# A change to a kernel

A Trainium2 kernel in Tile. Each change is traced through the code before it is run; then its result is given, and at the end why.

## The inputs

From the reference program:

~~~python
D_MODEL = 1024
BATCH = 1
SEQ = 256
DEPTH = 2
EPS = 1e-6
NEG_INF = -1e30
HEAD_DIM = 64
ATT_HEADS = 8
ATT_WIDTH = ATT_HEADS * HEAD_DIM
MOBA_BLOCK = 256
MOBA_TOPK = 3
MOBA_Q_CHUNK = 32
ROPE_THETA = 10000.0
CONV_WIDTH = 256
CONV_GROUPS = 4
CONV_KERNEL = 31
GLA_HEADS = 4
GLA_DK = 64
GLA_DV = 64
GLA_KWIDTH = GLA_HEADS * GLA_DK
GLA_VWIDTH = GLA_HEADS * GLA_DV
GLA_GATE_RANK = 16
GLA_TAU = 16.0
GLA_CHUNK = 64
MIX_WIDTH = ATT_WIDTH + CONV_WIDTH + GLA_VWIDTH
IN_WIDTH = 3 * ATT_WIDTH + 2 * CONV_WIDTH + 2 * GLA_KWIDTH + 2 * GLA_VWIDTH + GLA_GATE_RANK
D_FF = 2816
FFN_RES = 0.5
N_MOD = 9
CHUNK = 64
N_MEM = 256
Q_BLOCK = 128
NORM_EPS = 1e-6
NEG_INF_2 = -1e30
A_HEADS = 4
A_DK = 128
A_DV = 128
A_QK = A_HEADS * A_DK
A_V = A_HEADS * A_DV
SHORT_CONV = 4
B_WIDTH = 512
B_BLOCKS = 8
B_BLOCK_DIM = B_WIDTH // B_BLOCKS
B_CONV = 4
LRU_C = 8.0
C_HEADS = 4
C_DK = 64
C_DV = 2 * C_DK
D_HEADS = 4
Q_LORA = 256
KV_LORA = 128
D_NOPE = 64
D_ROPE = 32
D_DV = 128
X_HEADS = 4
def setup_inputs(seed=0):
    out = dict(first_inputs(seed))
    for name, value in second_inputs(seed + 1).items():
        if name != "x":
            out[name + "_2"] = value
    return out
def setup_inputs(seed=0):
    import zlib
    import numpy as np
    out = dict(_drawn_inputs(seed))
    spreads = {}
    factors = {'ffn1_norm': 4.182,
     'mix_norm': 3.017,
     'q_norm': 8.0,
     'k_norm': 8.0,
     'conv_b': 7.437,
     'conv_norm_g': 5.67,
     'conv_norm_b': 8.0,
     'gla_gate_b': 7.625,
     'gla_out_norm': 7.562,
     'ffn2_norm': 4.762,
     'norm_mix_2': 5.161,
     'norm_x_2': 8.0,
     'norm_mem_2': 8.0,
     'x_q_norm_2': 8.0,
     'x_k_norm_2': 8.0,
     'norm_ffn_2': 5.277,
     'ev_o_norm_2': 8.0,
     'ev_conv_b_b_2': 2.903,
     'ev_gate_a_b_2': 8.0,
     'ev_gate_x_b_2': 8.0,
     'od_c_q_norm_2': 8.0,
     'od_c_k_norm_2': 8.0,
     'od_lam_q1_2': 64.0,
     'od_lam_k1_2': 64.0,
     'od_c_sub_norm_2': 64.0,
     'od_q_lat_norm_2': 8.0,
     'od_kv_lat_norm_2': 8.0,
     'od_d_q_norm_2': 21.365,
     'od_d_k_norm_2': 8.0,
     'od_lam_q2_2': 3.559,
     'od_lam_k2_2': 3.521}
    for name, (base, spread) in spreads.items():
        noise = np.random.default_rng([zlib.crc32(name.encode()), seed]).standard_normal(out[name].shape)
        drawn = base * np.exp(spread * noise) if base else spread * noise
        out[name] = __import__('jax').numpy.asarray(drawn.astype(out[name].dtype))
    for name, factor in factors.items():
        out[name] = (out[name] * factor).astype(out[name].dtype)
    return out
~~~

## The kernel

This version passes the check below. Parts that the changes do not touch are left out, as marked.

~~~python
import math
from collections import defaultdict
from contextlib import ExitStack, contextmanager
import numpy as np
import concourse.bass as bass
import concourse.tile as tile
from concourse import mybir
F32 = mybir.dt.float32
F32R = mybir.dt.float32r
BF16 = mybir.dt.bfloat16
I32 = mybir.dt.int32
AF = mybir.ActivationFunctionType
ALU = mybir.AluOpType
AX = mybir.AxisListType
PSUM = bass.MemoryType.PSUM
P = 128
S = 256
D = 1024
NK = D // P
FF = 2816
NF = FF // P
PIECE = 8
PPT = 1
EPS = 1e-6
NEG = -1e30
EXPS, SILUS, GELUS = 6, 18, 11
TABLE_SETS = {AF.Exp: EXPS, AF.Ln: EXPS, AF.Silu: SILUS, AF.Tanh: SILUS, AF.Sin: SILUS, AF.Gelu_apprx_tanh: GELUS}
N_TILES = 550
GRAIN = 3
BANKS = {"pj": 4, "sc": 2, "ms": 2}
def _ceil(a, b):
    return -(-a // b)
def _fm(a):
    return a.reshape(-1, P).T
def _two(a):
    return np.tile(a, 2).reshape(P, 1)
def _rows(a):
    return np.tile(a.reshape(1, -1), (P, 1))
def _taps(a):
    t, c = a.shape
    return a.T.reshape(c // P, P, t).transpose(1, 0, 2).reshape(P, -1)
def _col96(a):
    out = np.zeros((P, 1), a.dtype)
    out[:96, 0] = a
    return out
COLS = (
# ... lines 47 to 63 left out
COL_AT = {}
# ... lines 65 to 68 left out
N_COLS = _at
# ... lines 70 to 116 left out
CONSTS = _constants()
def _pack_block(inp, desc, out):
    if desc is None:
        return
    name, layer, row, pieces = desc
    w = inp[name][layer]
    for to, frm, width in pieces:
        out[:, to : to + width] = w[row : row + P, frm : frm + width]
class Thread:
    def __init__(self, gen):
        self.gen, self.done, self.value = gen, False, None
    def step(self):
        try:
            next(self.gen)
        except StopIteration as e:
            self.done, self.value = True, e.value
        return self.done
class Kernel:
    def __init__(self, ctx, tc, aps):
# ... lines 136 to 140 left out
        pool = lambda name, bufs, **kw: ctx.enter_context(tc.tile_pool(name=name, bufs=bufs, **kw))
# ... lines 142 to 155 left out
    def t(self, pool, shape, dtype, tag, bufs=None):
        self.uid += 1
        kw = {} if bufs is None else {"bufs": bufs}
        return pool.tile(shape, dtype, tag=tag, name=f"{tag}_{self.uid}", **kw)
    def w(self, tag, shape=(P, S), dtype=F32, bufs=None):
        if bufs is None:
            bufs = 2
            if tuple(shape) == (P, S) and dtype == F32:
                tag, bufs = "s", self.shorts
        return self.t(self.ph, list(shape), dtype, tag, bufs)
    def spare(self, i):
        return self.t(self.hm, [P, S], F32, f"m{'hl'[i // 8]}{i % 8}")
    def bank(self, tag="ms"):
        self.live[tag] += 1
        return self.t(self.pps, [P, 512], F32, tag, BANKS[tag])
    def free(self, n=1, tag="pj"):
        self.live[tag] -= n
    def room(self, n=1, tag="pj"):
        for _ in range(200):
            if self.live[tag] + n <= BANKS[tag]:
                break
            yield
    @contextmanager
    def phase(self, name, shorts=14):
        old = self.ph
        self.live = dict.fromkeys(BANKS, 0)
        self.shorts = shorts
        with self.tc.tile_pool(name=name, bufs=1, reuse_waits="tile") as p:
            self.ph = p
            yield
        self.ph = old
    def col(self, name, i=0, n=None):
        at, width = COL_AT[name]
        return self.cols[:, at + i : at + (width if n is None else i + n)]
    def const(self, name):
        return self.cst[name]
    def load_consts(self, group, pool, dtype=None):
        values, at = CONSTS[group]
        c = self.t(pool, list(values.shape), F32, "c_" + group, 1)
        self.nc.sync.dma_start(c, self.aps["consts_" + group])
        if dtype is not None:
            b = self.t(self.cp, list(values.shape), dtype, "b_" + group)
            self.nc.vector.tensor_copy(b, c)
            c = b
        return {k: c[:, a : a + n] for k, (a, n) in at.items()}
    def order_after(self, ins, names):
        dep = mybir.DependencyInfo(mybir.DependencyClass.NoSync, mybir.DependencyReason.DATA)
        for n in names:
            self.tc.add_manual_dep(ins, n, dep, reason="table set")
    def tables(self, which):
        if which == self.table_set:
            return
        nc = self.nc
        load = mybir.InstLoadActFuncSet(name=nc.get_next_instruction_name(), act_func_set_id=which, ins=[], outs=[])
        nc.scalar.add_instruction(load)
        self.order_after(load, self.table_users or ([self.table_load] if self.table_load else []))
        self.table_set, self.table_load, self.table_users = which, load.name, []
    def act(self, out, in_, func, **kw):
        assert TABLE_SETS[func] == self.table_set, (func, self.table_set)
        ins = self.nc.scalar.activation(out, in_, func, **kw).ins
        self.order_after(ins, [self.table_load])
        self.table_users.append(ins.name)
    def hold(self, which):
        while self.table_set != which or self.switching:
            yield
        self.holds += 1
    def release(self):
        self.holds -= 1
    def switch(self, which):
        self.switching = True
        while self.holds:
            yield
        self.switching = False
        self.tables(which)
    def setup(self):
        nc, cp = self.nc, self.cp
        self.cols = self.t(cp, [P, N_COLS], F32, "cols")
        nc.sync.dma_start(self.cols, self.aps["cols"])
        self.eps = self.t(cp, [P, 1], F32, "eps")
        nc.vector.memset(self.eps, EPS)
        self.ones = self.t(cp, [P, P], F32, "ones")
        nc.vector.memset(self.ones, 1.0)
    def load_fm(self, name, pool, tag, bufs=None):
        out = []
        for k in range(NK):
            x = self.t(pool, [P, S], F32, f"{tag}{k}", bufs)
            self.nc.sync.dma_start(x, self.aps[name][k * P : (k + 1) * P])
            out.append(x)
        return out
    def _piece(self):
        nc = self.nc
        q = self.npiece % PPT
        if q == 0:
            assert self.npiece // PPT < N_TILES
            self.raw = self.t(self.rawp, [P, PPT, PIECE * P], F32, "raw")
            nc.sync.dma_start(self.raw, self.aps["wstream"][self.npiece // PPT].rearrange("p (a b) -> p a b", a=PPT))
        wh = self.t(self.wp, [P, PIECE * P], F32R, "wh")
        wl = self.t(self.wp, [P, PIECE * P], F32R, "wl")
        src = self.raw[:, q, :]
        a = nc.scalar.activation(wh, src, AF.Copy).ins
        b = nc.vector.tensor_tensor(wl, src, wh, op=ALU.subtract).ins
        if self.pins:
            self.order_after(a, self.pins[:1])
            self.order_after(b, self.pins[1:])
        self.npiece += 1
        self.ready.append((wh, wl))
    def block(self, name, layer, row, col, n=1):
        if self.nblk % PIECE + n > PIECE:
            pad = PIECE - self.nblk % PIECE
            self.order += [None] * pad
            self.nblk += pad
        i = self.nblk
        while self.npiece * PIECE < min(i + n + 2 * PIECE, N_TILES * PPT * PIECE):
            self._piece()
        for j in range(n):
            self.order.append((name, layer, row, ((0, col + j * P, P),) if isinstance(col, int) else col))
        self.nblk += n
        wh, wl = self.ready[i // PIECE]
        o = (i % PIECE) * P
        return wh[:, o : o + n * P], wl[:, o : o + n * P]
    def mm(self, out, lhsT, rhs, start=True, stop=True):
        self.nc.tensor.matmul(out, lhsT, rhs, start=start, stop=stop, skip_group_check=True)
    def mm3(self, out, a, b, start, stop):
        self.mm(out, a[0], b[0], start, False)
        self.mm(out, a[0], b[1], False, False) if a[0].shape[1] == P else self.mm(out, a[1], b[0], False, False)
        self.mm(out, a[1], b[0], False, stop) if a[0].shape[1] == P else self.mm(out, a[0], b[1], False, stop)
    def split(self, src, tag, bufs=2, pool=None):
        hi = self.t(pool or self.ph, [P, S], F32R, tag + "h", bufs)
        lo = self.t(pool or self.ph, [P, S], F32R, tag + "l", bufs)
        self.nc.scalar.activation(hi, src, AF.Copy)
        self.mark = self.nc.vector.tensor_tensor(lo, src, hi, op=ALU.subtract).ins.name
        return hi, lo
    def split_h(self, src, k):
        hi = self.t(self.xs, [P, S], F32R, f"xh{k}")
        lo = self.t(self.xs, [P, S], F32R, f"xl{k}")
        self.nc.scalar.activation(hi, src, AF.Copy)
        self.nc.vector.tensor_tensor(lo, src, hi, op=ALU.subtract)
        return hi, lo
    def weave(self, main):
        self.threads = []
        m = Thread(main)
        while not m.done or self.threads:
            if not m.done:
                m.step()
            for t in list(self.threads):
                if t.step():
                    self.threads.remove(t)
        return m.value
    def start(self, gen):
        t = Thread(gen)
        self.threads.append(t)
        return t
    def join(self, *threads):
        while not all(t.done for t in threads):
            yield
    def g_proj(self, h, name, layer, col, nk=NK, tag="pj"):
        if tag == "pj":
            yield from self.room()
        ps = self.bank(tag)[:, :S]
        for k in range(nk):
            self.mm3(ps, self.block(name, layer, k * P, col), h[k], k == 0, k == nk - 1)
            if k % GRAIN == GRAIN - 1:
                yield
        return ps
    def proj(self, *args, **kw):
        return self.whole(self.g_proj(*args, **kw))
    def whole(self, g):
        while True:
            try:
                next(g)
            except StopIteration as e:
                return e.value
    def g_proj_tok(self, h, name, layer, col, n, nk=NK):
        yield from self.room(2)
        ps = [self.bank("pj")[:, : n * P] for _ in range(2)]
        for k in range(nk):
            wh, wl = self.block(name, layer, k * P, col, n)
            for t in range(2):
                xh, xl = (a[:, t * P : (t + 1) * P] for a in h[k])
                self.mm(ps[t], xh, wh, k == 0, False)
                self.mm(ps[t], xh, wl, False, False)
                self.mm(ps[t], xl, wh, False, k == nk - 1)
                if n == 4 or t:
                    yield
        return ps
    def square(self, x, k):
        nc = self.nc
        sq = self.t(self.np, [P, S], F32, "sq", 3)
        nc.scalar.activation(sq, x, AF.Square)
        if 0 < k < NK - 2:
            s = self.t(self.np, [P, S], F32, "sqa", 2)
            nc.vector.tensor_tensor(s, self.sqs.pop(), sq, op=ALU.add)
            sq = s
        self.sqs.append(sq)
    def stats(self, out=None, units=0):
        nc = self.nc
        ps = self.bank()[:, :S]
        for n, sq in enumerate(self.sqs):
            self.mm(ps, self.ones, sq, n == 0, n == 2)
        self.sqs = []
        for _ in range(units):
            next(self.filler, None)
        self.rs = self.t(self.np, [P, S], F32, "rs", 1) if out is None else out
        self.act(self.rs, ps, AF.Ln, bias=self.eps, scale=1.0 / D)
        self.act(self.rs, self.rs, AF.Exp, scale=-0.5)
        self.pins = (self.table_users[-1],)
    def normed(self, x, k, gain, shift=None, rs=None, pool=None, tag="x"):
        nc = self.nc
        u = self.t(self.np, [P, S], F32, "u", 2)
# ... lines 365 to 389 left out
    def g_rstd(self, srcs, ones, scale, parts=slice(0, P)):
        nc = self.nc
        sqs = []
        for src, rows in srcs:
# ... lines 394 to 399 left out
        for n, sq in enumerate(sqs):
            self.mm(ss[parts], ones, sq[parts], n == 0, n == len(sqs) - 1)
        yield
        r = self.w("rs")
# ... lines 404 to 408 left out
    def g_rms2(self, srcs, gains, ones, scale, free=0):
        nc = self.nc
        sqs = []
        for src in srcs:
            sq = self.w("rsq")
            nc.scalar.activation(sq, src, AF.Square)
            sqs.append(sq)
        yield from self.hold(EXPS)
        yield
        ss = self.bank()
        for n, sq in enumerate(sqs):
            self.mm(ss[:, n * S : (n + 1) * S], ones, sq, n == 0, True)
        yield
        r = self.w("rs2", (P, 2 * S))
        self.act(r, ss, AF.Ln, bias=self.eps, scale=scale)
        self.act(r, r, AF.Exp, scale=-0.5)
        self.release()
        yield
        out = []
        for n, (src, gain) in enumerate(zip(srcs, gains)):
            o = self.w("rms")
            nc.vector.scalar_tensor_tensor(o, src, gain, r[:, n * S : (n + 1) * S], op0=ALU.mult, op1=ALU.mult)
            out.append(o)
        self.free(free)
        return out
    def g_rms(self, ps, ones, scale, gain, parts=slice(0, P), free=0):
        r = yield from self.g_rstd([(ps, parts)], ones, scale, parts)
        out = self.w("rms")
        self.nc.vector.scalar_tensor_tensor(out[parts], ps, gain, r[parts], op0=ALU.mult, op1=ALU.mult)
        self.free(free)
        return out
    def residual(self, ps, x, f, gate):
        y = x[f]
        if gate is None:
            self.nc.vector.tensor_tensor(y, ps, x[f], op=ALU.add)
        else:
            self.nc.vector.scalar_tensor_tensor(y, ps, gate[:, f : f + 1], x[f], op0=ALU.mult, op1=ALU.add)
        if not self.last:
            self.square(y, f)
        return y
    def accumulators(self):
        b = [self.bank("pj") for _ in range(4)]
        return [b[f % 4][:, (f // 4) * S : (f // 4 + 1) * S] for f in range(NK)]
    def g_out(self, o, order, name, layer, x, gate=None, units=0):
        get = lambda k: o[k].value if isinstance(o[k], Thread) else o[k]
        early, late = order[:-1], order[-1]
        acc, todo, fresh = [None] * 4, [[] for _ in range(4)], set(range(4))
        def add(b):
            if acc[b] is None:
                acc[b] = self.bank("pj")
            for k in todo[b]:
                for half in range(2):
                    self.mm3(acc[b][:, half * S : (half + 1) * S], self.block(name, layer, k * P, (b + 4 * half) * P), get(k),
                             b in fresh, False)
                    fresh.discard(b)
            todo[b] = []
        for k in early:
            if isinstance(o[k], Thread):
                yield from self.join(o[k])
            for b in range(4):
                todo[b].append(k)
                if acc[b] is not None or self.live["pj"] < BANKS["pj"]:
                    add(b)
                    yield
        for b in range(4):
            if acc[b] is None:
                yield from self.room()
                add(b)
        if isinstance(o[late], Thread):
            yield from self.join(o[late])
        for half in range(2):
            for b in range(4):
                f = b + 4 * half
                out = acc[b][:, half * S : (half + 1) * S]
                self.mm3(out, self.block(name, layer, late * P, f * P), get(late), False, True)
                self.residual(out, x, f, gate)
        self.stats(units=units)
        return x
    def ffn(self, x, wi, wo, layer, gain, shift=None, gate=None, between=None, units=0, last=False):
        nc = self.nc
        with self.phase(f"ffn{self.uid}"):
            acc, hs = None, []
            for j in range(NF):
                if j == 0:
                    h, (pa, pb) = self.whole(self.g_first(x, gain, shift, [(wi, layer, 0), (wi, layer, FF)]))
                    self.tables(SILUS)
                else:
                    pa = self.proj(h, wi, layer, j * P, tag="sc")
                    pb = self.proj(h, wi, layer, FF + j * P, tag="ms")
                sa = self.w("sa")
                self.act(sa, pa, AF.Silu)
                m = self.w("m")
                nc.vector.tensor_tensor(m, pb, sa, op=ALU.mult)
                hs.append(self.split(m, "hs", 4))
                if between is not None:
                    between(j)
                if acc is None:
                    self.live["pj"] = 0
                    acc = self.accumulators()
                if 0 < j:
                    for f in range(NK):
                        self.mm3(acc[f], self.block(wo, layer, (j - 1) * P, f * P), hs[j - 1], j == 1 and f < 4, False)
            self.tables(EXPS)
            self.last = last
            for f in range(NK):
                self.mm3(acc[f], self.block(wo, layer, (NF - 1) * P, f * P), hs[-1], False, True)
                self.residual(acc[f], x, f, gate)
            if not last:
                self.stats(units=units)
        return x
    def ada_tile(self, layer, t):
        nc = self.nc
        raw = self.t(self.adaraw, [P, D], F32, "adaraw", self.ada_bufs)
        nc.sync.dma_start(raw, self.aps["adastream"][layer * 72 + t])
        ins = nc.vector.scalar_tensor_tensor(raw, raw, 1.0, self.cact, op0=ALU.mult, op1=ALU.mult,
                                             accum_out=self.mod[layer][t // 8][:, t % 8 : t % 8 + 1]).ins
        if self.mark:
            self.order_after(ins, [self.mark])
    def ada_finish(self, layer, i):
        nc = self.nc
        m = self.mod[layer][i]
        at = COL_AT[f"ada_b{layer}"][0] + 8 * i
        nc.vector.tensor_tensor(m, m, self.cols[:, at : at + 8], op=ALU.add)
        norm = ("ffn1_norm", "mix_norm", "ffn2_norm")[i // 3]
        if i % 3 == 1:
            nc.vector.scalar_tensor_tensor(m, m, 1.0, self.col(f"{norm}{layer}"), op0=ALU.add, op1=ALU.mult)
        elif i % 3 == 2 and i != 5:
            nc.vector.tensor_scalar(m, m, 0.5, None, op0=ALU.mult)
        return m
    def make_ada(self, rows):
        for layer, i in rows:
            self.mod[layer][i] = self.t(self.adap, [P, 8], F32, f"mod{layer}_{i}")
            for t in range(8 * i, 8 * i + 8):
                self.ada_tile(layer, t)
                if t % 8 == 7:
                    self.ada_finish(layer, i)
                yield
    def g_rope_tables(self, name, inv, pool):
        nc = self.nc
# ... lines 548 to 562 left out
        for c in (c1, c2, c3):
            nc.vector.scalar_tensor_tensor(a, n, -c, a, op0=ALU.mult, op1=ALU.add)
        nc.vector.tensor_scalar(a, a, math.pi, -math.pi, op0=ALU.min, op1=ALU.max)
        yield
        sin, cos = (self.t(pool, [P, S], F32, n) for n in ("sin", "cos"))
# ... lines 568 to 589 left out
        return outs
    def g_softmax(self, heads, scale, mask, bias=None):
        nc = self.nc
        spans = [(0, P), (P, 3 * P)] if mask is not None else [(0, S), (S, 2 * S)]
        width = spans[1][1]
        scs, out = [], []
        for q, k in heads:
            sc = self.bank("sc")
            for t, (a, b) in enumerate(spans):
                self.mm(sc[:, a:b], q[:, t * P : (t + 1) * P], k[:, : b - a], t == 0, mask is None or bias is not None)
                if mask is not None and bias is None:
                    self.mm(sc[:, b - P : b], self.bf["ident"], mask, False, True)
            scs.append(sc)
            yield
        for sc in scs:
            src = sc
            if bias is not None:
                src = self.w("scb", (P, width))
                nc.vector.scalar_tensor_tensor(src, bias[0], bias[1], sc[:, :width], op0=ALU.mult, op1=ALU.add)
            mx = self.w("mx", (P, 2), bufs=6)
            for t, (a, b) in enumerate(spans):
                nc.vector.tensor_reduce(mx[:, t : t + 1], src[:, a:b], axis=AX.X, op=ALU.max, negate=True)
            nc.vector.tensor_scalar(mx, mx, scale, None, op0=ALU.mult)
            out.append((src, mx))
        yield
        res = []
        for src, mx in out:
            e = self.w("e", (P, width), bufs=self.n_e)
            sm = self.w("sm", (P, 2), bufs=6)
            for t, (a, b) in enumerate(spans):
                self.act(e[:, a:b], src[:, a:b], AF.Exp, bias=mx[:, t : t + 1], scale=scale,
                                     accum_out=sm[:, t : t + 1])
            res.append((e, sm))
        yield
        for e, sm in res:
            nc.vector.reciprocal(sm, sm)
        return res, spans
    def g_weigh(self, ps, spans, vs, po, parts=(slice(0, P),)):
        nc = self.nc
        width = spans[1][1]
        full = width == 512
        order = [(0, 0), (1, 0), (1, 1)] if not full else [(0, 0), (1, 0), (0, 1), (1, 1)]
        ptss = []
        for p in ps:
            pt = self.bank()
            for i, (t, m) in enumerate(order):
                src = p[:, spans[t][0] + m * P : spans[t][0] + (m + 1) * P]
                nc.tensor.transpose(pt[:, i * P : (i + 1) * P], src, self.const("ident"))
            pts = self.w("pts", (P, width), bufs=3)
            nc.scalar.activation(pts, pt[:, :width], AF.Copy)
            ptss.append(pts)
            yield
        po.append(self.bank()[:, :S])
        outs = [po[0][a] for a in parts]
        for v, pts, out in zip(vs, ptss, outs):
            self.mm(out, v[0], pts[:, :S], True, False)
        for v, pts, out in zip(vs, ptss, outs):
            if full:
                self.mm(out, v[1], pts[:, S:512], False, True)
            else:
                self.mm(out[:, P:S], v[1], pts[:, S : S + P], False, True)
        yield
    def g_attend(self, heads, vs, scale, mask, po, parts=(slice(0, P),)):
        res, spans = yield from self.g_softmax(heads, scale, mask)
        for e, sm in res:
            for t, (a, b) in enumerate(spans):
                self.nc.vector.tensor_scalar(e[:, a:b], e[:, a:b], sm[:, t : t + 1], None, op0=ALU.mult)
        yield
        yield from self.g_weigh([e for e, _ in res], spans, vs, po, parts)
    def mixer(self, x, l):
        with self.phase(f"mix{l}", 20):
            self.n_e = 4
            return self.weave(self.g_mixer(x, l))
    def g_mixer(self, x, l):
        nc = self.nc
        W = "mix_w_in"
        o = [None] * 8
        pad, sr = [], []
        cols = [(W, l, c + i * P) for i in range(2) for c in (1792, 1536)]
        h, ps = yield from self.g_first(x, self.mod[l][4], self.mod[l][3], cols)
        self.tables(SILUS)
        for i in range(2):
            g, a = ps[2 * i], ps[2 * i + 1]
            s = self.w("sg")
            self.act(s, g, AF.Tanh, scale=0.5)
            p = self.w("pad", (P, 30 + S))
            nc.gpsimd.memset(p[:, :30], 0.0)
            nc.vector.scalar_tensor_tensor(p[:, 30:], s, 1.0, a, op0=ALU.add, op1=ALU.mult)
            self.free(2)
            pad.append(p)
        for i in range(2):
            r = yield from self.g_proj(h, W, l, 2816 + i * P)
            s = self.w("sr", bufs=2)
            self.act(s, r, AF.Silu)
            self.free()
            sr.append(s)
        self.tables(EXPS)
        conv = self.start(self.g_conv(pad, l))
        ps = self.bank("pj")
        for k in range(NK):
            c = slice((l * NK + k) * 16, (l * NK + k + 1) * 16)
            self.mm3(ps[:16, :S], (self.smallh[:, c], self.smalll[:, c]), h[k], k == 0, k == NK - 1)
        cg = self.w("cg", bufs=1)
        nc.vector.tensor_copy(cg[:16], ps[:16, :S])
        self.free()
        gates = [self.start(self.g_gla_gate(cg, l, i)) for i in range(2)]
        pv = yield from self.g_proj_tok(h, W, l, 2560, 2)
        vt = []
        for t in range(2):
            v = self.w("cv", bufs=2)
            nc.scalar.activation(v, pv[t], AF.Copy)
            self.free()
            vt.append(v)
        for i in range(2):
            cq = yield from self.g_proj(h, W, l, 2048 + i * P)
            ck = yield from self.g_proj(h, W, l, 2304 + i * P)
            o[6 + i] = self.start(self.g_gla(cq, ck, vt, gates[i], sr[i], l, i))
        pv = yield from self.g_proj_tok(h, W, l, 1024, 4)
        va = []
        for t in range(2):
            v = self.w("va", (P, 512))
            nc.scalar.activation(v, pv[t], AF.Copy)
            self.free()
            va.append(v)
        for i in range(4):
            q = yield from self.g_proj(h, W, l, i * P)
            k = yield from self.g_proj(h, W, l, 512 + i * P)
            o[i] = self.start(self.g_pair(q, k, va, l, i))
        yield from self.join(conv)
        o[4], o[5] = conv.value
        return (yield from self.g_out(o, [6, 7, 4, 5, 0, 1, 2, 3], "mix_w_out", l, x, self.mod[l][5], units=self.units[l, 1]))
    def g_conv(self, pad, l):
        nc = self.nc
        taps = self.w("taps", (P, 62), bufs=1)
        nc.vector.tensor_scalar(taps, self.col(f"conv_w{l}"), 0.5, None, op0=ALU.mult)
        ns = []
        for i in range(2):
            tap = lambda j: taps[:, 31 * i + j : 31 * i + j + 1]
            y = self.w("cy")
            nc.vector.tensor_scalar(y, pad[i][:, :S], tap(0), self.col(f"conv_b{l}", i, 1), op0=ALU.mult, op1=ALU.add)
            for j in range(1, 31):
                nc.vector.scalar_tensor_tensor(y, pad[i][:, j : j + S], tap(j), y, op0=ALU.mult, op1=ALU.add)
                if j % 3 == 2:
                    yield
            pm = self.bank()[:, :S]
            self.mm(pm, self.const("b64"), y)
            yield
            nc.vector.tensor_tensor(y, y, pm, op=ALU.subtract)
            ns.append((yield from self.g_rms(y, self.const("b64"), 1.0, self.col(f"conv_norm_g{l}", i, 1))))
        out = []
        self.tables(SILUS)
        for i in range(2):
            s = self.w("cs")
            self.act(s, ns[i], AF.Silu, bias=self.col(f"conv_norm_b{l}", i, 1))
            ns[i] = s
        self.tables(EXPS)
        for i in range(2):
            out.append(self.split(ns[i], "ob"))
        yield
        return out
    def g_gla_gate(self, cg, l, i):
        nc = self.nc
        pz = self.bank()[:, :S]
        self.mm(pz, self.gatew[:, l * S + i * P : l * S + (i + 1) * P], cg[:16])
        yield
        gb = self.col(f"gla_gate_b{l}", i, 1)
        z = self.w("gz")
        nc.scalar.activation(z, pz, AF.Abs, bias=gb)
        mn = self.w("gmn")
        nc.vector.tensor_scalar(mn, pz, gb, 0.0, op0=ALU.add, op1=ALU.min)
        self.act(z, z, AF.Exp, scale=-1.0)
        self.act(z, z, AF.Ln, bias=1.0)
        yield
        nc.vector.tensor_tensor(mn, mn, z, op=ALU.subtract)
        G = self.w("gG")
        nc.vector.tensor_tensor_scan(G, self.const("scan"), mn, 0.0, op0=ALU.mult, op1=ALU.add)
        yield
        eG, emG, dG = self.w("geG"), self.w("gemG"), self.w("gdG")
        self.act(eG, G, AF.Exp, scale=1.0 / 16.0)
        self.act(emG, G, AF.Exp, scale=-1.0 / 16.0)
        G4 = G.rearrange("p (c t) -> p c t", c=4)
        nc.vector.tensor_tensor(dG.rearrange("p (c t) -> p c t", c=4), G4[:, :, 63:64].broadcast_to([P, 4, 64]), G4,
                                op=ALU.subtract)
        self.act(dG, dG, AF.Exp, scale=1.0 / 16.0)
        yield
        return eG, emG, dG
    def g_gla(self, cq, ck, vt, gate, sr, l, i):
        nc = self.nc
        ident = self.const("ident")
        yield from self.join(gate)
        eG, emG, dG = gate.value
        qt, kt, ke = self.w("gqt"), self.w("gkt"), self.w("gke")
        nc.vector.tensor_tensor(ke, ck, dG, op=ALU.mult)
        nc.vector.scalar_tensor_tensor(qt, cq, 0.125, eG, op0=ALU.mult, op1=ALU.mult)
        nc.vector.tensor_tensor(kt, ck, emG, op=ALU.mult)
        self.free(2)
        yield
        pk = self.bank()[:, :S]
        for t in range(2):
            nc.tensor.transpose(pk[:, t * P : (t + 1) * P], ke[:, t * P : (t + 1) * P], ident)
# ... lines 790 to 793 left out
        for hh in range(2):
# ... lines 795 to 799 left out
            A = self.w("gA")
# ... lines 801 to 831 left out
    def g_pair(self, pq, pk, va, l, i):
        b64 = self.const("b64")
        q, k = yield from self.g_rms2([pq, pk], [self.col(f"q_norm{l}"), self.col(f"k_norm{l}")], b64, 1.0, 2)
        q, k = yield from self.g_rope([q, k], *self.rope1, self.const("half"))
        r = [slice(64 * n, 64 * n + 64) for n in range(2)]
        po = []
        vs = [[va[t][:, i * P + 64 * n : i * P + 64 * n + 64] for t in range(2)] for n in range(2)]
        yield from self.g_attend([(q[a], k[a]) for a in r], vs, 0.125, self.bf["causal"], po, r)
        return self.split(po[0], "oa", 4)
# ... lines 841 to 858 left out
    def g_memory(self, l):
        self.mem = []
        for k in range(NK):
            m = self.w("memt", bufs=2)
            self.nc.sync.dma_start(m, self.aps["memT"][k * P : (k + 1) * P])
            yield
            self.mem.append(self.normed(m, k, self.col(f"norm_mem{l}"), None, self.rmem, self.hm, "m"))
            yield
    def g_filler(self):
        nc = self.nc
        W = "x_wkv_2"
# ... lines 870 to 895 left out
    def g_keys(self, l):
        for kk in self.keys:
            r = yield from self.g_rstd([(kk, slice(0, P))], self.ones, 1.0 / P)
            self.nc.vector.scalar_tensor_tensor(kk, kk, self.col(f"x_k_norm{l}"), r, op0=ALU.mult, op1=ALU.mult)
            yield
    def cross(self, x, l):
        with self.phase(f"cross{l}", 16):
            self.n_e = 3
            return self.weave(self.g_cross(x, l))
    def g_cross(self, x, l):
        ks, vs = self.keys, self.values
        if l == 0:
            self.start(self.g_memory(1))
        def head(ps, i):
            q = yield from self.g_rms(ps, self.ones, 1.0 / P, self.col(f"x_q_norm{l}"), free=1)
            po = []
            yield from self.g_attend([(q, ks[i])], [[v[:, i * P : (i + 1) * P] for v in vs]], P**-0.5, None, po)
            return self.split(po[0], "xo", 4)
        h, ps = yield from self.g_first(x, self.col(f"norm_x{l}"), None, [("x_wq_2", l, i * P) for i in range(4)])
        o = [self.start(head(p, i)) for i, p in enumerate(ps)]
        return (yield from self.g_out(o, [0, 1, 2, 3], "x_wo_2", l, x, units=self.units[2 + l, 1]))
    def g_conv4(self, ps, taps, bias, y):
        nc = self.nc
# ... lines 919 to 931 left out
    def softplus(self, out, z, shape):
        nc = self.nc
        a, u, v = self.w("spa", shape), self.w("spu", shape), self.w("spv", shape)
        nc.scalar.activation(a, z, AF.Abs)
        self.act(a, a, AF.Exp, scale=-1.0)
        nc.vector.tensor_scalar(u, a, 1.0, None, op0=ALU.add)
        self.act(v, u, AF.Ln)
        nc.vector.tensor_scalar(u, u, -1.0, None, op0=ALU.add)
        nc.vector.tensor_tensor(a, a, u, op=ALU.subtract)
        nc.vector.tensor_tensor(v, v, a, op=ALU.add)
        nc.vector.scalar_tensor_tensor(out, z, 0.0, v, op0=ALU.max, op1=ALU.add)
    def even(self, x):
        with self.phase("even", 18):
            return self.weave(self.g_even(x))
    def g_even(self, x):
        nc = self.nc
        W = "ev_w_in_2"
# ... lines 949 to 966 left out
        def short(ps, n, i):
            y = yield from self.g_conv4(ps, self.col("ev_conv_qkv", 4 * (n + i), 4), None, self.w("c4a", bufs=8))
            yield from self.hold(SILUS)
            self.act(y, y, AF.Silu)
            self.release()
            return y
        def operands(i, first=None):
            out = []
            for j, n in enumerate((0, 4, 8)):
                ps = first[j] if first else (yield from self.g_proj(h, W, 0, (n + i) * P))
                out.append(self.start(short(ps, n, i)))
            return out
        def z(i):
            ps = yield from self.g_proj(h, W, 0, 1536 + i * P)
            sz = self.spare(i)
            self.act(sz, ps, AF.Silu)
            self.free()
            return sz
        def pair(ops, i):
            yield from self.switch(SILUS)
            szs = []
            for n in range(2):
                szs.append((yield from z(i + n)))
            for n in range(2):
                yield from self.join(*ops[n])
            return [[t.value for t in ops[n]] + [szs[n]] for n in range(2)]
        def deltas(ops, i):
            yield from self.room()
            po = {"bank": self.bank("pj"), "fresh": True, "left": 2}
            for n in range(2):
                o[i + n] = self.start(self.g_delta(ops[n], gates, i + n, po))
        a = yield from operands(0, first)
        b = yield from operands(1)
        yield from self.join(gates)
        ops = yield from pair([a, b], 0)
        yield from self.switch(EXPS)
# ... lines 1003 to 1017 left out
        yield from self.switch(SILUS)
        yield from self.join(*xb)
        yield from self.switch(GELUS)
        for i in range(4):
# ... lines 1022 to 1028 left out
        for i in range(4):
            o[4 + i] = self.start(self.g_lru(xb[i].value, gel[i], lc, i))
        return (yield from self.g_out(o, [4, 5, 6, 7, 0, 1, 2, 3], "ev_w_out_2", 0, x, units=self.units[2, 0]))
    def g_gates(self, pb):
        nc = self.nc
        rows = self.w("brows", bufs=1)
# ... lines 1035 to 1075 left out
        g, _, ncum, _, _ = gates
# ... lines 1077 to 1112 left out
    def g_lru(self, gates, gel, lc, i):
# ... lines 1114 to 1119 left out
        nc.vector.scalar_tensor_tensor(a2, a2, 1.0, th, op0=ALU.add, op1=ALU.mult)
        nc.vector.tensor_scalar(a2, a2, -0.25, 2.0**-62, op0=ALU.mult, op1=ALU.max)
        yield
        self.act(a2, a2, AF.Ln)
# ... lines 1124 to 1131 left out
    def g_delta(self, ops, gates, i, pair):
# ... lines 1133 to 1141 left out
        _, beta, _, becum, kds = gates.value
# ... lines 1143 to 1151 left out
        for t, n, rows, cc in chunks:
            self.mm(pk[rows, t * 64 : t * 64 + 64], kn[:, cc], kb[:, cc], t == 0, True)
        for t, n, rows, cc in chunks:
# ... lines 1155 to 1161 left out
        NT = self.w("NT", (P, 2, 64))
# ... lines 1163 to 1180 left out
        for t, n, rows, cc in chunks:
# ... lines 1182 to 1207 left out
        for t, n, rows, cc in chunks:
# ... lines 1209 to 1221 left out
        for c, (t, n, rows, cc) in enumerate(chunks):
# ... lines 1223 to 1254 left out
    def odd(self, x):
        with self.phase("odd", 20):
            self.n_e = 6
            return self.weave(self.g_odd(x))
    def g_odd(self, x):
        nc = self.nc
        W = "od_w_in_2"
# ... lines 1262 to 1268 left out
        def kv_latent():
            kv = yield from self.g_rms(pkv, self.ones, 1.0 / P, self.col("od_kv_lat_norm"), free=1)
            return self.split(kv, "kv")
# ... lines 1272 to 1307 left out
        for t in range(2):
# ... lines 1309 to 1311 left out
            vc.append(a)
        yield from self.join(kv, ql, krot)
        kv, ql, krot = kv.value, ql.value, krot.value[0]
        yield from self.room(2)
# ... lines 1316 to 1331 left out
        for i in range(4):
# ... lines 1333 to 1342 left out
            o[i] = self.start(self.g_diff(q, k, vc, dist, lm, sub, i))
        return (yield from self.g_out(o, [4, 5, 6, 0, 1, 2, 7, 3], "od_w_out_2", 0, x, units=self.units[3, 0]))
    def g_q_latent(self, pq):
        r = yield from self.g_rstd([(p, slice(0, P)) for p in pq], self.ones, 1.0 / 256)
        out = []
        for i in range(2):
            a = self.w("qlat")
            self.nc.vector.scalar_tensor_tensor(a, pq[i], self.col("od_q_lat_norm", i, 1), r, op0=ALU.mult, op1=ALU.mult)
            out.append(self.split(a, "ql"))
            self.free()
        yield
        return out
# ... lines 1355 to 1386 left out
        slope = 2.0 ** (-8.0 * (i + 1) / 4)
        r = [slice(64 * n, 64 * n + 64) for n in range(2)]
        res, spans = yield from self.g_softmax([(q[a], k[a]) for a in r], 0.125, self.bf["chunked"], (dist, -8.0 * slope))
        (e1, s1), (e2, s2) = res
        nc.vector.tensor_scalar(s2, s2, lm, None, op0=ALU.mult)
        for t, (a, b) in enumerate(spans):
            nc.vector.tensor_scalar(e2[:, a:b], e2[:, a:b], s2[:, t : t + 1], None, op0=ALU.mult)
            nc.vector.scalar_tensor_tensor(e1[:, a:b], e1[:, a:b], s1[:, t : t + 1], e2[:, a:b],
                                           op0=ALU.mult, op1=ALU.subtract)
        yield
        po = []
        yield from self.g_weigh([e1], spans, [[a[:, i * P : (i + 1) * P] for a in vc]], po)
        on = yield from self.g_rms(po[0], self.ones, 1.0 / P, sub)
        return self.split(on, "yc", 4)
    def g_prepare(self):
        nc = self.nc
        yield from self.g_mem_stats()
        yield from self.g_memory(0)
        self.cst = self.load_consts("both", self.cp)
        self.cst.update(self.load_consts("first", self.adap))
        self.bf = self.load_consts("masks", self.ph, BF16)
        yield
        raw = self.w("smallraw", (P, 320), bufs=1)
        nc.sync.dma_start(raw, self.aps["smallw"])
        self.smallh = self.t(self.cp, [P, 320], F32R, "smallh")
        self.smalll = self.t(self.cp, [P, 320], F32R, "smalll")
        nc.scalar.activation(self.smallh, raw, AF.Copy)
        nc.vector.tensor_tensor(self.smalll, raw, self.smallh, op=ALU.subtract)
        self.gatew = self.t(self.adap, [16, 2 * S], F32, "gatew")
        nc.sync.dma_start(self.gatew, self.aps["gatew"])
        yield
        self.rope1 = yield from self.g_rope_tables("positions", self.const("inv"), self.adap)
    def g_prepare2(self):
        self.rope2 = yield from self.g_rope_tables("positions_2", self.const("inv2"), self.late)
    def run(self, stop=None):
        nc = self.nc
        self.setup()
        self.mod = [[None] * 9, [None] * 9]
        ada_ctx = ExitStack()
        self.adap = ada_ctx.enter_context(self.tc.tile_pool(name="ada", bufs=1))
        self.cact = self.t(self.adap, [P, D], F32, "cact")
        nc.sync.dma_start(self.cact, self.aps["c"].partition_broadcast(P))
        self.tables(SILUS)
        self.act(self.cact, self.cact, AF.Silu)
        self.units = defaultdict(int, {(0, 0): 2, (0, 1): 2, (0, 2): 1, (1, 0): 1, (2, 1): 3, (2, 2): 2, (3, 0): 1})
        self.filler = self.g_filler()
        x = self.load_fm("xT", self.xp, "x")
        with self.tc.tile_pool(name="ada0", bufs=1) as self.adaraw:
            self.ada_bufs = 8
            for _ in self.make_ada([(0, 0), (0, 1)]):
                pass
        self.adaraw, self.ada_bufs = self.adap, 2
        self.tables(EXPS)
        for k in range(NK):
            self.square(x[k], k)
        self.stats()
        def between(gens):
            left = [0.0] * len(gens)
            def go(j):
                for n, (gen, per) in enumerate(gens):
                    left[n] += per / (NF - 1)
                    while left[n] >= 1.0 - 1e-6 or j == NF - 1:
                        left[n] -= 1.0
                        if next(gen, self) is self:
                            break
            return go
        done = lambda name: name == stop
        for l in range(2):
            m = self.mod[l]
            rows = {0: ([(0, i) for i in range(2, 8)], [(0, 8), (1, 0), (1, 1), (1, 2)]),
                    1: ([(1, i) for i in range(3, 8)], [(1, 8)])}[l]
            gens = [[(self.make_ada(r), 8 * len(r))] for r in rows]
            if l == 0:
                gens[0].append((self.g_prepare(), 38))
            x = self.ffn(x, "ffn1_w_in", "ffn1_w_out", l, m[1], m[0], LazyGate(self, l, 2), between(gens[0]), self.units[l, 0],
                         done(f"f1_{l}"))
            if done(f"f1_{l}"):
                break
            x = self.mixer(x, l)
            if done(f"mx_{l}"):
                break
            x = self.ffn(x, "ffn2_w_in", "ffn2_w_out", l, m[7], m[6], LazyGate(self, l, 8), between(gens[1]), self.units[l, 2],
                         done(f"f2_{l}"))
            if done(f"f2_{l}"):
                break
        else:
            ada_ctx.close()
            self.late = self.ctx.enter_context(self.tc.tile_pool(name="late", bufs=1))
            self.cst.update(self.load_consts("second", self.late))
            ada_ctx = ExitStack()
            for l in range(2):
                x = self.even(x) if l == 0 else self.odd(x)
                if done(f"m2_{l}"):
                    break
                x = self.cross(x, l)
                if done(f"xa_{l}"):
                    break
                last = l == 1 or done(f"f3_{l}")
                x = self.ffn(x, "ffn_w_in_2", "ffn_w_out_2", l, self.col(f"norm_ffn{l}"), units=self.units[2 + l, 2], last=last,
                             between=None if l else between([(self.g_prepare2(), 5)]))
                if last:
                    break
        for k in range(NK):
            nc.sync.dma_start(self.aps["out_0_dram"][k * P : (k + 1) * P], x[k])
        ada_ctx.close()
class LazyGate:
    def __init__(self, kernel, layer, i):
        self.k, self.layer, self.i = kernel, layer, i
    def __getitem__(self, key):
        return self.k.mod[self.layer][self.i][key]
def build(stop=None):
    import concourse.bacc as bacc
    nc = bacc.Bacc("TRN2", target_bir_lowering=False, num_devices=1)
    shapes = {
        "wstream": ((N_TILES, P, PPT * PIECE * P), F32),
        "adastream": ((144, P, D), F32),
        "cols": ((P, N_COLS), F32),
        "c": ((D,), F32),
        "xT": ((D, S), F32),
        "memT": ((D, S), F32),
        "positions": ((S,), I32),
        "positions_2": ((S,), I32),
        "smallw": ((P, 320), F32),
        "gatew": ((16, 2 * S), F32),
        "lruw": ((P, 8 * P), F32),
    }
    shapes.update({"consts_" + g: (v.shape, F32) for g, (v, _) in CONSTS.items()})
    aps = {n: nc.dram_tensor(n, s, dt, kind="ExternalInput").ap() for n, (s, dt) in shapes.items()}
    aps["out_0_dram"] = nc.dram_tensor("out_0_dram", (D, S), F32, kind="ExternalOutput").ap()
    with tile.TileContext(nc) as tc, ExitStack() as ctx:
        k = Kernel(ctx, tc, aps)
        k.run(stop)
    return nc, k.order
def arrays(inp, order):
    inp = {n: np.asarray(a) for n, a in inp.items()}
    stream = np.zeros((N_TILES, P, PPT * PIECE * P), np.float32)
    for i, desc in enumerate(order):
        t, b = divmod(i, PPT * PIECE)
        _pack_block(inp, desc, stream[t, :, b * P : (b + 1) * P])
    ada = inp["ada_w"].transpose(0, 2, 1).reshape(144, P, D)
    small = [inp["mix_w_in"][l][:, 3072:3088].reshape(NK, P, 16).transpose(1, 0, 2).reshape(P, -1) for l in range(2)]
    small.append(inp["ev_w_in_2"][0][:, 2048:2056].reshape(NK, P, 8).transpose(1, 0, 2).reshape(P, -1))
    lru = np.zeros((P, 8, P), np.float32)
    for n, name in enumerate(("ev_gate_a_w_2", "ev_gate_x_w_2")):
        for b in range(8):
            o = 64 * (b % 2)
            lru[o : o + 64, 4 * n + b // 2, o : o + 64] = inp[name][0][b]
    return {
# ... lines 1535 to 1547 left out
def kernel(**inputs):
    from concourse.bass_utils import run_bass_kernel_spmd
    nc, order = build()
    r = run_bass_kernel_spmd(nc, [arrays(inputs, order)], core_ids=[0])
    out = np.asarray(r.results[0]["out_0_dram"])
    return np.ascontiguousarray(out.T)[None]
~~~

## The check

Each version is built for the chip and then run in the instruction-level simulator with its race detector on. The run must end, and the outputs must be finite and agree with the reference within bounds. A version can fail by a data race, a semaphore race, a deadlock, NaN or inf, wrong values, a read of memory that it has not written, or a refusal by the build. The simulator fills memory that was never written with NaN and refuses most reads of bytes that still belong to an earlier tile. Tile gives a tile its slot at its first write; tiles of one tag take their slots in the order in which the code first writes them, while other ready work may be reordered; a deadlock over slots is found when the kernel is built.

## Change 1, to the kernel above

~~~diff
--- before.py
+++ after.py
@@ -291,8 +291,9 @@
         self.nc.scalar.activation(hi, src, AF.Copy)
         self.nc.vector.tensor_tensor(lo, src, hi, op=ALU.subtract)
         return hi, lo
-    def weave(self, main):
-        self.threads = []
+    def weave(self, main, *others):
+        self.threads = [Thread(g) for g in others]
+        self.others = list(self.threads)
         m = Thread(main)
         while not m.done or self.threads:
             if not m.done:
@@ -475,7 +476,7 @@
                 yield from self.room()
                 add(b)
         if isinstance(o[late], Thread):
-            yield from self.join(o[late])
+            yield from self.join(o[late], *self.others)
         for half in range(2):
             for b in range(4):
                 f = b + 4 * half
@@ -656,10 +657,14 @@
                 self.nc.vector.tensor_scalar(e[:, a:b], e[:, a:b], sm[:, t : t + 1], None, op0=ALU.mult)
         yield
         yield from self.g_weigh([e for e, _ in res], spans, vs, po, parts)
-    def mixer(self, x, l):
+    def mixer(self, x, l, rows=()):
+        def spread(gen, every):
+            for _ in gen:
+                for _ in range(every):
+                    yield
         with self.phase(f"mix{l}", 20):
             self.n_e = 4
-            return self.weave(self.g_mixer(x, l))
+            return self.weave(self.g_mixer(x, l), spread(self.make_ada(rows), 32 // max(1, len(rows))))
     def g_mixer(self, x, l):
         nc = self.nc
         W = "mix_w_in"
@@ -717,7 +722,7 @@
             o[i] = self.start(self.g_pair(q, k, va, l, i))
         yield from self.join(conv)
         o[4], o[5] = conv.value
-        return (yield from self.g_out(o, [6, 7, 4, 5, 0, 1, 2, 3], "mix_w_out", l, x, self.mod[l][5], units=self.units[l, 1]))
+        return (yield from self.g_out(o, [6, 7, 4, 5, 0, 1, 2, 3], "mix_w_out", l, x, LazyGate(self, l, 5), units=self.units[l, 1]))
     def g_conv(self, pad, l):
         nc = self.nc
         taps = self.w("taps", (P, 62), bufs=1)
@@ -1453,16 +1458,16 @@
         done = lambda name: name == stop
         for l in range(2):
             m = self.mod[l]
-            rows = {0: ([(0, i) for i in range(2, 8)], [(0, 8), (1, 0), (1, 1), (1, 2)]),
-                    1: ([(1, i) for i in range(3, 8)], [(1, 8)])}[l]
-            gens = [[(self.make_ada(r), 8 * len(r))] for r in rows]
+            rows = {0: ([(0, i) for i in (2, 3, 4, 6, 7)], [(0, 5)], [(0, 8), (1, 0), (1, 1), (1, 2)]),
+                    1: ([(1, i) for i in range(3, 8)], [], [(1, 8)])}[l]
+            gens = [[(self.make_ada(r), 8 * len(r))] for r in (rows[0], rows[2])]
             if l == 0:
                 gens[0].append((self.g_prepare(), 38))
             x = self.ffn(x, "ffn1_w_in", "ffn1_w_out", l, m[1], m[0], LazyGate(self, l, 2), between(gens[0]), self.units[l, 0],
                          done(f"f1_{l}"))
             if done(f"f1_{l}"):
                 break
-            x = self.mixer(x, l)
+            x = self.mixer(x, l, rows[1])
             if done(f"mx_{l}"):
                 break
             x = self.ffn(x, "ffn2_w_in", "ffn2_w_out", l, m[7], m[6], LazyGate(self, l, 8), between(gens[1]), self.units[l, 2],
~~~

### Trace

1. The diff, in order.
 - `weave(self, main, *others)`: `self.threads` starts with the extra threads, and `self.others` keeps a copy.
 - `g_out`: the last join also waits on `self.others`.
 - `mixer`: takes `rows`, defines `spread`, and weaves `make_ada(rows)` beside `g_mixer`. It touches tag `adaraw` (2 bufs, pool `ada`), tag `mod0_5` and DRAM `adastream`.
 - `g_mixer`: the gate becomes `LazyGate(self, l, 5)`.
 - `run`: `rows` gets three entries per layer. Row (0,5) leaves ffn1 of layer 0, and `mixer` receives `rows[1]`.

2. Does every modulation row still have a writer before its reader?
 - Layer 0: (0,0) and (0,1) are made before the loop. `rows[0]` gives 2, 3, 4, 6, 7; the mixer gives 5; `rows[2]` gives (0,8), (1,0), (1,1), (1,2).
 - Layer 1: `rows[0]` gives 3 to 7, `rows[1]` is empty, `rows[2]` gives 8.
 - All eighteen rows appear exactly once. `gens` uses `(rows[0], rows[2])`, so `gens[0]` feeds ffn1 and `gens[1]` feeds ffn2. `g_mixer` reads `self.mod[l][4]` and `self.mod[l][3]`, both in `rows[0]`.

3. Does ffn1 still exhaust its generator with the new count? `per` is now 8 * 5 = 40, and NF - 1 = 21, so about 1.9 tiles go out per trip. At j = 0 one tile goes out and 0.905 is left. At j = 10 one or two go out. At j = 21 the clause `or j == NF - 1` drains the generator until `next(gen, self) is self`. The 40 tiles finish before `LazyGate(self, l, 2)` is read by the residuals, which follow the j loop. `g_prepare` keeps its own count of 38 and writes no tile that the ada rows use.

4. How does the new thread run? `every` is 32 // max(1, 1) = 32.
 - Weave round one: `m.step()` runs `g_first` to its first yield. The ada thread then creates `mod0_5`, emits tile 40 and yields.
 - The inner `for _ in range(every)` does not disturb the outer iterator, although both use `_`. Tile 41 goes out at round 33, tile 44 at round 129, tile 47 at round 225. The thread ends at round 257.
 - At t = 47, `t % 8 == 7` holds, so `ada_finish(0, 5)` is emitted in the same step, before the last 32 yields.
 - Layer 1: `make_ada([])` ends on the first step, and the thread is removed.

5. Can the main thread read the gate too early? `o[3]` is a `Thread` from `self.start(self.g_pair(...))`, and `late` is 3, so the branch `isinstance(o[late], Thread)` is taken. `join` loops until all are done, which includes the ada thread. Only then does `self.residual(out, x, f, gate)` evaluate `gate[:, f : f + 1]` through `self.k.mod[self.layer][self.i][key]`. All eight columns and the bias add come earlier in code order. For layer 1, `mod[1][5]` was built in ffn1. That closes the stale or None read.

6. Can that join hang the tracer? While main yields in `join`, `weave` steps every thread in `list(self.threads)`. The ada thread waits on nothing: it takes no bank, `hold`, `switch` or `room`. It therefore ends by round 257 at the latest. `room` gives up after 200 yields, but it is never called past this join, and the ada thread does not change `self.live`. In `cross`, `even` and `odd` no extra generator is passed, so `self.others` is empty and defined, and the join is as before. `ffn` has no call to `g_out`.

7. Is the value of row 5 the same? DRAM index is `layer * 72 + t` with t = 40 to 47. Columns are `t % 8`, 0 to 7, of `self.mod[layer][t // 8]`, and t // 8 = 5. In `ada_finish`, i = 5 gives i % 3 == 2 but `i != 5` is false, so only the bias at offset 8 * 5 = 40 is added. That matches the unscaled gate of the earlier version.

8. Are memory and lifetimes safe? The tile [P, 8] with tag `mod0_5` comes from `self.adap`, as do `adaraw` with 2 bufs and `self.cact`. The `ada0` pool is closed, but `self.adaraw, self.ada_bufs = self.adap, 2` ran first. `ada_ctx.close()` comes only after the layer loop. The set of tags in each pool is unchanged, so no new bytes arise. Opening a new tag in the outer pool while an inner phase pool is open also happens for `mod0_2` inside ffn1.

9. Can slots deadlock? With two `adaraw` slots, tile 42's DMA needs the release of tile 40 or of tile 41, and the only accessors of each are its DMA and its `scalar_tensor_tensor`. That instruction waits on `cact` and on `self.mark`. The mark is always a Vector instruction of an earlier-traced `split`, such as the last `hs` split of ffn1 at round one, or `ob` and `oa` later. Every such edge points backwards in code order. No instruction of the mixer except the residuals needs `mod0_5`, and they come after it in code order. So code order is itself a valid schedule, and no cycle is formed by the added work.

10. Could the NoSync edge drop a needed wait? The edge only orders two instructions on Vector, and `mark`'s output is not read by the ada instruction. Real data edges (DMA to raw, accumulator column to `ada_finish`, `m` to the residual's pointer scalar) come from Tile's access tracking. The Trainium skill's VectorE page warns that a [P,1] statistic read by the next Vector instruction without a semaphore is stale; here `m` is a tracked tile, so that read carries its wait.

11. Engine legality and PSUM. `raw` and `self.cact` are full 128-partition SBUF tiles starting at partition 0, so both inputs share a quadrant. No PSUM operand is added. The held `acc[b]` banks sit idle during the extra join rounds, and the late `mm3` calls use start False after them, with the same written-bits as before. No ada instruction touches a bank or the activation table, so `table_users` and `pins` keep their meaning.

12. Does the weight stream shift? `block` records `self.order` as it is traced, and `arrays` packs from that order. The ada thread calls no `block`, and the other threads keep their relative stepping, so either way the packing agrees. `g_first` is left out; it receives the same arguments, and no guess is made about it.

13. Weighing. No fault is found that is certain or merely possible on some order. The riskiest new access is the residual's read of `mod[0][5]`, closed by `yield from self.join(o[late], *self.others)` with the lazy lookup. Remaining risk is a scheduler effect from moved Vector work. The forecast is a pass.

Verdict before the run: it passes the check (chance of passing: 92 in 100).

### Result

The version passed the check.

## Why change 1 passed

A near version read memory that it had not written, or went out of bounds:

~~~text
RuntimeError: Attempt to read data for sbuf tensor mod0_5_561_2908 (id: 509) accessed memory that's uninitialized
~~~

From that version to this one:

~~~diff
--- before.py
+++ after.py
@@ -294,4 +294,5 @@
     def weave(self, main, *others):
         self.threads = [Thread(g) for g in others]
+        self.others = list(self.threads)
         m = Thread(main)
         while not m.done or self.threads:
@@ -476,5 +477,5 @@
                 add(b)
         if isinstance(o[late], Thread):
-            yield from self.join(o[late])
+            yield from self.join(o[late], *self.others)
         for half in range(2):
             for b in range(4):
@@ -664,5 +665,5 @@
         with self.phase(f"mix{l}", 20):
             self.n_e = 4
-            return self.weave(self.g_mixer(x, l), spread(self.make_ada(rows), 60 // max(1, len(rows))))
+            return self.weave(self.g_mixer(x, l), spread(self.make_ada(rows), 32 // max(1, len(rows))))
     def g_mixer(self, x, l):
         nc = self.nc
~~~

Row (0,5) is now built inside the layer 0 mixer, and the residuals there read it. That read was the likeliest break. Tile orders accesses by the order in which the code writes them, so a gate column read before its `ada_tile` is traced has no producer to wait for.

`spread` with `every` = 32 emits tiles 40 to 47 at weave rounds 1, 33, ... 225. `ada_finish` comes in the last of those steps, and the thread ends at round 257. `yield from self.join(o[late], *self.others)` keeps the main thread out of the residual loop until then. `LazyGate` looks the tile up only inside that loop.

The near version lacked `self.others` and joined only `o[late]`. With `60 // max(1, len(rows))` its last tile came at round 421. The tile itself already existed from round 1, so the lookup succeeded. Its message names `mod0_5` as uninitialized, so at least one residual was traced ahead of the `accum_out` write of its column; which column is not shown.

Spacing 32 alone guarantees nothing, because the main thread's round count depends on left-out lines. A version with 32 and no join is not run. The join holds for any count. The message agrees with the deciding rule.

On a chip. No chip run of this version is shown, and a pass in the simulator leaves that open.

The trace in hindsight. The forecast was right. Step 5 decided it, by following `join` to the lazy read, with step 4 supplying the emission rounds and `ada_finish` in tile 47's step.

Recounted: 1 + 32 * 7 = 225, end at 257; 8 * 5 = 40 tiles over 21 is about 1.905 per trip, with 0.905 left after the first; DRAM tiles 40 to 47 map to columns 0 to 7 of row 5.

Step 4's remark on `g_first` and its first yield rests on left-out lines, as step 12 admits for its arguments. The result settles, for this build and simulator run, the slot doubt in step 9 and step 13's worry about moved Vector work.

To carry over. When work that fills a tile moves to a cooperatively stepped generator, check that the generator has traced the fill before the consumer's code traces its first read, as the join ensures here. A step spacing that merely tends to finish in time does not order the read.
